# A change to a kernel

A Trainium2 kernel in raw Bass. Each change is traced through the code before it is run; then its result is given, and at the end why.

## The inputs

From the reference program:

~~~python
D_MODEL = 1024
BATCH = 1
SEQ = 256
DEPTH = 2
GRID_W = 64
CTX_LEN = 256
EPS = 1e-6
FOURIER_HEADS = 4
FOURIER_HEAD_DIM = D_MODEL // 8
FOURIER_WIDTH = FOURIER_HEADS * FOURIER_HEAD_DIM
HEAD_DIM = 64
N_Q_HEADS = (D_MODEL // 2) // HEAD_DIM
N_KV_HEADS = 2
GQA_GROUP = N_Q_HEADS // N_KV_HEADS
ATTN_WIDTH = N_Q_HEADS * HEAD_DIM
KV_WIDTH = N_KV_HEADS * HEAD_DIM
Q_END = FOURIER_WIDTH + ATTN_WIDTH
IN_WIDTH = Q_END + 2 * KV_WIDTH
MIX_WIDTH = FOURIER_WIDTH + ATTN_WIDTH
WINDOW = 128
BLOCK = 128
ROPE_THETA = 10000.0
POOL_WINDOWS = (2, 4, 8, 16)
POOL_GROUP = D_MODEL // len(POOL_WINDOWS)
FFN_HIDDEN = ((-(-8 * D_MODEL // 3)) + 255) // 256 * 256
N_EVEN = (DEPTH + 1) // 2
N_ODD = DEPTH // 2
DEPTH_2 = 1
DN_HEADS = 8
DN_HEAD_DIM = 128
DN_W = DN_HEADS * DN_HEAD_DIM
DN_CONV = 4
DN_CHUNK = 64
NSA_HEADS = 16
NSA_GROUPS = 4
NSA_REP = NSA_HEADS // NSA_GROUPS
NSA_HEAD_DIM = 64
NSA_W = NSA_HEADS * NSA_HEAD_DIM
NSA_KV_W = NSA_GROUPS * NSA_HEAD_DIM
NEG = -1e30
def setup_inputs(seed=0):
    out = dict(first_inputs(seed))
    for name, value in second_inputs(seed + 1).items():
        if name != "x":
            out[name + "_2"] = value
    return out
def setup_inputs(seed=0):
    import zlib
    import numpy as np
    out = dict(_drawn_inputs(seed))
    spreads = {}
    factors = {'ctx': 2.927,
     'norm_mix_g': 3.026,
     'attn_sink': 64.0,
     'norm_mix_2': 4.391,
     'dn_out_norm_2': 8.0,
     'nsa_q_norm_2': 8.0,
     'nsa_k_norm_cmp_2': 200.0,
     'nsa_k_norm_slc_2': 92.262,
     'nsa_k_norm_win_2': 34.4,
     'cmp_pos_k_2': 8.0,
     'cmp_pos_v_2': 29.736,
     'norm_mlp_2': 12.586}
    for name, (base, spread) in spreads.items():
        noise = np.random.default_rng([zlib.crc32(name.encode()), seed]).standard_normal(out[name].shape)
        drawn = base * np.exp(spread * noise) if base else spread * noise
        out[name] = __import__('jax').numpy.asarray(drawn.astype(out[name].dtype))
    for name, factor in factors.items():
        out[name] = (out[name] * factor).astype(out[name].dtype)
    return out
~~~

## The kernel

This version passes the check below. Parts that the changes do not touch are left out, as marked.

~~~python
from contextlib import ExitStack
import numpy as np
import concourse.bass as bass
from concourse import mybir
F32 = mybir.dt.float32
F32R = mybir.dt.float32r
ALU = mybir.AluOpType
ACT = mybir.ActivationFunctionType
AX = mybir.AxisListType.X
D = 1024
T = 256
KT = 8
EPS = 1e-6
NH0 = 22
NH2 = 32
# ... lines 16 to 27 left out
    def add(name, n, size=SLOT, split=True, first=0):
# ... lines 29 to 104 left out
    def up(self, *steps):
        self.n += 1
        for s in steps:
            assert self.value.setdefault(s, self.n) == self.n, s
        return self.sem, 1
# ... lines 110 to 113 left out
    def at(self, *step):
        step = step[0] if len(step) == 1 else step
        return self.sem, self.value[step] if self.counted else 0
# ... lines 117 to 119 left out
    def wait_ge(self, sem, value):
        if self.seen.get(id(sem), 0) < value:
            self.seen[id(sem)] = value
            self.eng.wait_ge(sem, value)
# ... lines 124 to 132 left out
    def take(self, *until):
        i = self.n % self.count
        self.n += 1
        before, self.until[i] = self.until[i], until
        return i, before
class Flow:
# ... lines 139 to 178 left out
    def take(self, name, ahead=AHEAD):
        n = self.unit
        c, o, size = UNITS[n]
        assert PLAN[c][0] == name, (name, PLAN[c])
        if o == 0:
            assert c == self.chunk, (name, c, self.chunk)
            self.chunk += 1
        self.unit += 1
        new = self.split_to(n)
        for k in range(n + 1, min(n + ahead + 1, len(UNITS))):
            if k >= self.split:
                if self.uheld[k % NUNIT] or not self.may_load(UNITS[k][0]):
                    break
                new += self.split_to(k)
        self.fetch()
        return n, new
# ... lines 195 to 203 left out
    def done(self, n):
        self.uheld[n % NUNIT] = False
# ... lines 206 to 211 left out
    slot_of, earlier = [], []
# ... lines 213 to 236 left out
NORMS = ("mix0", "ctx", "ffn0", "mix1", "ffn1", "fin", "mix2", "mlp2")
HALVES = (slice(0, 64), slice(64, 128))
# ... lines 239 to 241 left out
def program(nc, a):
    ctx = ExitStack()
    with ctx:
# ... lines 245 to 249 left out
        def sem(name):
            return ctx.enter_context(nc.semaphore(name))
        def scope():
            area.append(ExitStack())
        def close():
            area.pop().close()
# ... lines 256 to 261 stand in the diff
        s_col, s_con0, s_x, s_c, s_ctx, s_con1, s_con2 = [sem(f"s_in{i}") for i in range(7)]
        s_out = sem("s_out")
        ring = sb("ring", [128, NSLOT, SLOT])
        whi = sb("whi", [128, NUNIT, UNIT], F32R)
        wlo = sb("wlo", [128, NUNIT, UNIT], F32R)
        col = sb("col", [128, NCOLS])
# ... lines 268 to 271 left out
        sq = sb("sq", [128, KT, T])
# ... lines 273 to 376 left out
        hh2 = sb("hh2", [128, NH2, T], F32R)
        hl2 = sb("hl2", [128, NH2, T], F32R)
        close()
        def K(name, lo=0, hi=None):
            i, s, e = CON[name]
            return con[i][:, s + lo:(e if hi is None else s + hi)]
        def C(name, lo=0, hi=None):
# ... lines 384 to 387 left out
        def flat(ap):
            return ap.rearrange("p a t -> p (a t)")
        def chunk(c):
# ... lines 391 to 393 left out
            if region(c) == 2:
                return (flat(qk[:, 0:8, :]), vtm[:, :, :, :].rearrange("p h t d -> p (h t d)"))[s - NSLOT][:, 0:size]
# ... lines 396 to 398 left out
        def unit_of(n):
            c, o, size = UNITS[n]
            return chunk(c)[:, o:o + size], whi[:, n % NUNIT, 0:size], wlo[:, n % NUNIT, 0:size]
        def lo_done(n):
            return lo_dve.at(n)
        ones, ident = K("ones"), K("ident")
# ... lines 405 to 407 left out
        fTrow = flat(fT[0:2, :, :])
        erg = Msb[:, :, :].rearrange("p n c -> p (n c)")[:, 0:1536].rearrange("p (n c) -> p n c", n=4)
        Ebuf, rg = erg[:, 0:2, :], erg[:, 2:4, :]
        Mq = flat(R1[:, 0:12, :]).rearrange("p (h c) -> p h c", h=8)
        Wc = flat(R1[:, 12:16, :]).rearrange("p (h c) -> p h c", h=8)
        Wb = flat(R1[:, 16:24, :]).rearrange("p (n c) -> p n c", n=16)
        XY = flat(qk[:, 0:8, :]).rearrange("p (n z c i) -> p n z c i", n=4, z=2, c=4)
        Ys = flat(qk[:, 8:16, :]).rearrange("p (n c) -> p n c", n=16)
# ... lines 416 to 421 stand in the diff
            return ps[:, 0:T].rearrange("p (c i) -> p c i", c=4)
        def heads4(ps):
            return ps[:, :].rearrange("p (n c) -> p n c", n=4)
        bank_of, act_tmp, dve_tmp = {}, {}, {}
        def ps_of(step):
            return bank[bank_of.get(step, 0)]
# ... lines 428 to 431 left out
        def tensor_program(te):
            P, F = Waiter(te), Flow()
            turn, until_of = {}, {}
            def take(of, step, *until):
                b = of[turn.get(of, 0) % len(of)]
                turn[of] = turn.get(of, 0) + 1
                for mark, s in until_of.get(b, ()):
                    P.wait_ge(*mark.at(s))
                until_of[b] = until
                bank_of[step] = b
                return bank[b]
            def mm3(out, wh, wl, rh, rl, start, stop, skip=False):
                te.matmul(out, wh, rh, start=start, stop=False, skip_group_check=skip)
                te.matmul(out, wh, rl, start=False, stop=False, skip_group_check=skip)
                return te.matmul(out, wl, rh, start=False, stop=stop, skip_group_check=skip)
            def product(n, rh, rl, ready, out):
                _, hi, lo = unit_of(n)
                P.wait_ge(*lo_done(n))
                for k in range(KT):
                    P.wait_ge(*dve.at(ready, k))
                    c = slice(k * 128, (k + 1) * 128)
                    end = mm3(out, hi[:, c], lo[:, c], rh[:, k, :], rl[:, k, :], k == 0, k == KT - 1)
                F.done(n)
# ... lines 455 to 459 left out
            def mean_square(norm, k):
                if k == 0:
                    for t in range(2):
                        take(RA, ("ms", norm, t), (act, ("sd", norm)))
                P.wait_ge(*act.at("sq", norm, k))
                for t in range(2):
                    end = te.matmul(ps_of(("ms", norm, t))[:, t:t + 1], sq[:, k, t * 128:(t + 1) * 128], ones[:, 0:1], start=k == 0, stop=k == KT - 1)
# ... lines 467 to 487 stand in the diff
                    for t in range(2):
                        end = te.matmul(banks[i][:, t:t + 1], src[:, k, t * 128:(t + 1) * 128], ones[:, 0:1],
                                        start=first and t == 0, stop=last, skip_group_check=True)
                    return end
                P.wait_ge(*pool.at("sum", "fin", KT - 2))
                part(0, 0, sq, True, False)
                P.wait_ge(*pool.at("sum", "mix2", KT - 2))
                part(1, 0, z8, True, False)
                idle(1)
                P.wait_ge(*act.at("sq", "fin", KT - 1))
                part(0, KT - 1, sq, False, True).then_inc(*pe.up(("ms", "fin")))
                P.wait_ge(*act.at("sq", "mix2", KT - 1))
                part(1, KT - 1, z8, False, True).then_inc(*pe.up(("ms", "mix2")))
                idle(1)
            def spread(norm, slot=None):
                ps = take(RO, ("spread", norm), (dve, ("used", norm)))
                idle(2 * (norm not in ("mix0", "ctx", "fin")))
                P.wait_ge(*dve.at("rs", norm))
                for t in range(2):
                    end = te.matmul(ps[:, t * 128:(t + 1) * 128], columns(dev[:, NORMS.index(norm) if slot is None else slot, t:t + 1]), ident, start=True, stop=True)
# ... lines 508 to 514 stand in the diff
                for u in us:
                    P.wait_ge(*lo_done(u))
                for k in range(KT):
                    c = slice(k * 128, (k + 1) * 128)
                    P.wait_ge(*act.at("xh", norm, k))
                    for u, (out, clear) in zip(us, outs):
                        _, hi, lo = unit_of(u)
                        te.matmul(out, hi[:, c], xh[:, k, :], start=clear and k == 0, stop=False, skip_group_check=True)
                        te.matmul(out, lo[:, c], xh[:, k, :], start=False, stop=False, skip_group_check=True)
                    P.wait_ge(*dve.at(norm, k))
                    for u, (out, _), step in zip(us, outs, steps):
                        _, hi, _ = unit_of(u)
                        end = te.matmul(out, hi[:, c], xl[:, k, :], start=False, stop=k == KT - 1, skip_group_check=True)
                        if k == KT - 1:
                            end.then_inc(*pe.up(step, ("unit", u)))
                for u in us:
                    F.done(u)
                settle(xh)
            for e in range(2):
                take(RG, ("row", e), (act, ("row", e)))
# ... lines 535 to 565 left out
            for n in range(4):
                u, _ = F.take("mixin")
                ps = take(RG, ("q", n), (act, ("qraw", n)))
                product(u, xh, xl, "mix0", ps[:, 0:T]).then_inc(*pe.up(("q", n), ("unit", u)))
# ... lines 570 to 576 left out
            for j in range(4):
                u, _ = F.take("mixin")
                ps = take(RG, ("f", j), (act, ("f", j)))
                product(u, xh, xl, "mix0", ps[:, 0:T]).then_inc(*pe.up(("f", j), ("unit", u)))
# ... lines 581 to 586 left out
            product(u, xch, xcl, "ctx", ps[:, 0:T]).then_inc(*pe.up("kc", ("unit", u)))
            rotate(4)
            u, _ = F.take("mixin")
            _, hi, lo = unit_of(u)
            P.wait_ge(*lo_done(u))
            for e, (rh, rl) in enumerate(((xh, xl), (xch, xcl))):
                for t in range(2):
# ... lines 594 to 598 left out
                    end.then_inc(*pe.up(("v", e, t), ("unit", u)) if (e, t) == (1, 1) else pe.up(("v", e, t)))
# ... lines 600 to 663 left out
            for j in range(8):
                u, _ = F.take("mixout")
                ps = take(RG, ("mo", j), (dve, ("h", "ffn0", j)))
                product(u, ah, al, "a", ps[:, 0:T]).then_inc(*pe.up(("mo", j), ("unit", u)))
# ... lines 668 to 670 left out
            def swiglu(layer, norm, after):
# ... lines 672 to 676 left out
                for j in range(NH0):
# ... lines 678 to 680 left out
                    for e in range(2 if j else 0):
                        u, _ = F.take(f"w13_{layer}")
                        product(u, xh, xl, norm, ps[:, e * T:(e + 1) * T]).then_inc(*pe.up(("up", layer, j, e), ("unit", u)))
# ... lines 684 to 689 left out
                for j in range(8):
                    ps = take(RG, ("down", layer, j), (dve, ("h", after, j)))
                    for k in range(NH0):
                        if n % 8 == 0:
                            u, _ = F.take(f"w2_{layer}")
                            _, hi, lo = unit_of(u)
                            P.wait_ge(*lo_done(u))
# ... lines 697 to 699 left out
                        steps = [("unit", u)] * (n % 8 == 7) + [("down", layer, j)] * (k == NH0 - 1)
                        if steps:
                            end.then_inc(*pe.up(*steps))
# ... lines 703 to 717 left out
            for g in range(4):
                if g % 2 == 0:
# ... lines 720 to 722 left out
                    _, hi, lo = unit_of(u)
                    P.wait_ge(*lo_done(u))
                for t in range(2):
# ... lines 726 to 731 left out
                    end.then_inc(*pe.up(("z", g, t), ("unit", u)) if g % 2 and t else pe.up(("z", g, t)))
# ... lines 733 to 752 left out
            def gates():
                u, _ = F.take("tm0")
                _, hi, lo = unit_of(u)
                P.wait_ge(*lo_done(u))
# ... lines 757 to 760 left out
                end.then_inc(*pe.up("gtT", ("unit", u)))
# ... lines 762 to 785 left out
            def f1(j):
                u, _ = F.take("f1")
                ps = take(RG, ("f1", j), (act, ("f1", j)))
                product(u, xh, xl, "mix2", ps[:, 0:T]).then_inc(*pe.up(("f1", j), ("unit", u)))
# ... lines 790 to 882 left out
            def values2(e):
                two = [take(RG, ("vsw", e, t), (act, ("vsw", e, t))) for t in range(2)]
                for k in range(KT):
                    if k % 4 == 0:
                        u, _ = F.take("tm1")
                        _, hi, lo = unit_of(u)
                        P.wait_ge(*lo_done(u))
# ... lines 890 to 893 left out
                    if k % 4 == 3:
                        end.then_inc(*pe.up(("unit", u), ("vsw", e)) if k == 7 else pe.up(("unit", u)))
# ... lines 896 to 955 left out
            for s, j in enumerate(F2):
# ... lines 957 to 960 left out
                product(u, xh, xl, "mix2", ps[:, 0:T]).then_inc(*pe.up(("f2", j), ("unit", u)))
# ... lines 962 to 965 left out
            def fill_z(j):
                u, _ = F.take("f3")
                ps = take(RO, ("zz", j), (dve, ("zz", j)))
                product(u, xh, xl, "mix2", ps[:, 0:T]).then_inc(*pe.up(("zz", j), ("unit", u)))
            def gated(name, j, rh, rl, ready, of):
                ps = take(of, (name, j), (dve, (name, j)))
                u, _ = F.take(name)
                product(u, xh, xl, "mix2", ps[:, 0:T]).then_inc(*pe.up((name, j, 0), ("unit", u)))
                u, _ = F.take(name)
                product(u, rh, rl, ready, ps[:, T:2 * T]).then_inc(*pe.up((name, j, 1), ("unit", u)))
# ... lines 976 to 987 left out
            def decay(hd):
# ... lines 989 to 993 left out
                te.matmul(ps[:, T:384], K("mgt"), r[:, T:384], start=True, stop=True, skip_group_check=True).then_inc(*pe.up(("decay", hd)))
# ... lines 995 to 1096 left out
            for p2 in range(4):
                fill((1, 1, 2, 2)[p2])
                ps = take(RA, ("odb", p2), (dve, ("on2", p2)))
                P.wait_ge(*dve.at("odrs"))
                for e in range(2):
                    for t in range(2):
                        o = e * T + t * 128
                        end = te.matmul(ps[:, o:o + 128], columns(odev[:, t, 2 * p2 + e:2 * p2 + e + 1]), ident, start=True, stop=True)
                end.then_inc(*pe.up(("odb", p2)))
            settle(xh)
            for j in range(8):
                gated("gd", j, odh, odl, "od_", RG)
            pe.note(("x", "mix2"))
            for j in range(8):
                u, _ = F.take("wout2")
                ps = take(RG, ("res", j), (dve, ("h", "mlp2", j)))
                product(u, mxh, mxl, "mx", ps[:, 0:T]).then_inc(*pe.up(("res", j), ("unit", u)))
                if j == 0:
                    settle(mxh)
            mean_square_rest("mlp2")
# ... lines 1117 to 1122 stand in the diff
                u, _ = F.take("up")
                ps = take(RG, ("mup", j), (act, ("mup", j)))
# ... lines 1125 to 1147 stand in the diff
            temps = Turns(3)
            def temp(step, *until):
                i, before = temps.take(*until)
                for mark, s in before:
                    A.wait_ge(*mark.at(s))
                act_tmp[step] = i
                return tmp[:, i, :]
            def split(units):
                for n in units:
                    x, hi, _ = unit_of(n)
                    A.wait_ge(*landed(UNITS[n][0]))
                    if n >= NUNIT:
                        A.wait_ge(*pe.at("unit", n - NUNIT))
                    sc.activation(hi, x, ACT.Copy).then_inc(*hi_done.up(n))
            def weights(name, ahead=AHEAD):
                n, new = F.take(name, ahead)
                split(new)
                F.done(n)
# ... lines 1166 to 1170 left out
            def square(norm, k, src, landed_, free):
# ... lines 1172 to 1177 left out
                sc.activation(sq[:, k, :], src[:, k, :], ACT.Square).then_inc(*act.up(("sq", norm, k)))
            def deviation(norm):
                d = dev[:, NORMS.index(norm), :]
                A.wait_ge(*pe.at("ms", norm))
                if norm in ("mix0", "ctx", "mix2"):
                    for t in range(2):
                        sc.activation(d[:, t:t + 1], ps_of(("ms", norm, t))[:, t:t + 1], ACT.Sqrt, bias=C("eps"), scale=1.0 / D).then_inc(*act.up(*[("sd", norm)] * t))
                else:
                    sc.activation(d, ps_of(("ms", norm, 0))[:, 0:2], ACT.Sqrt, bias=C("eps"), scale=1.0 / D).then_inc(*act.up(("sd", norm)))
            def upper(norm, shift, hi, free=None):
                if free:
                    A.wait_ge(*pe.at(free))
                for k in range(KT):
                    A.wait_ge(*dve.at("r", norm, k))
                    r = tv_of((norm, k))
                    if shift is not None:
                        sc.activation(hi[:, k, :], r, ACT.Identity, bias=shift[:, k:k + 1]).then_inc(*act.up(("xh", norm, k)))
                    else:
                        sc.activation(hi[:, k, :], r, ACT.Copy).then_inc(*act.up(("xh", norm, k)))
# ... lines 1197 to 1210 left out
            for e in range(2):
                A.wait_ge(*pe.at("ada0", 3))
                sc.activation(fTrow[:, e * 512:(e + 1) * 512], ps_of(("row", e))[0:2, :], ACT.Copy).then_inc(*act.up(("row", e)))
# ... lines 1214 to 1219 left out
            def turned_raw(n):
                A.wait_ge(*pe.at("q", n))
                sc.activation(temp(("qraw", n), (dve, ("rotated", n)), (dve, ("q", n))), ps_of(("q", n))[:, 0:T], ACT.Copy).then_inc(*act.up(("qraw", n)))
# ... lines 1223 to 1228 left out
            for j in range(4):
                weights("mixin")
                A.wait_ge(*pe.at("f", j))
                sc.activation(fT[:, j, :], ps_of(("f", j))[:, 0:T], ACT.Copy).then_inc(*act.up(("f", j)))
# ... lines 1233 to 1237 left out
            sc.activation(kT[:, 1, :], ps_of("kc")[:, 0:T], ACT.Copy).then_inc(*act.up("kc"))
            weights("mixin")
            for e in range(2):
                for t in range(2):
                    A.wait_ge(*pe.at("v", e, t))
                    sc.activation(v0[:, e, t, :], ps_of(("v", e, t))[:, 0:128], ACT.Copy).then_inc(*act.up(("v", e, t)))
            c_dft = F.raw("dft")
            for i in range(N0 + 3):
# ... lines 1246 to 1253 left out
                if 0 <= i - 1 < 4:
                    A.wait_ge(*pe.at("fo", i - 1))
                    sc.activation(ah[:, i - 1, :], ps_of(("fo", i - 1))[:, 0:T], ACT.Copy).then_inc(*act.up(("ah", i - 1)))
                    if i == 4:
                        F.used(c_dft)
                if i < 4:
                    for t in range(2):
                        A.wait_ge(*pe.at("g", i, t))
                        sc.activation(temp(("g", i, t), (pe, ("fo", i))), ps_of(("g", i, t))[:, 0:T], ACT.Copy).then_inc(*act.up(("g", i, t)))
                if 0 <= i - 2 < N0:
# ... lines 1264 to 1267 left out
                    for u in range(2):
                        A.wait_ge(*pe.at("pt", i - 2, u))
                        sc.activation(PTs[:, (i - 2) % 2, u, :], ps_of(("pt", i - 2, u))[:, :], ACT.Copy).then_inc(*act.up(("pt", i - 2, u)))
                if 0 <= i - 3 < N0:
                    j, t = PAIRS0[i - 3]
                    if t == 1:
                        A.wait_ge(*pe.at("pv", i - 3))
                        sc.activation(ah[:, 4 + j, :], ps_of(("o", j))[:, 0:T], ACT.Copy).then_inc(*act.up(("ah", 4 + j)))
# ... lines 1276 to 1285 left out
            def swiglu(layer, norm, after, free, ahead):
# ... lines 1287 to 1294 left out
                def store(j):
# ... lines 1296 to 1299 left out
                    sc.activation(hh[:, j, :], ta_of(("silu", layer, j)), ACT.Copy).then_inc(*act.up(("hh", layer, j)))
# ... lines 1301 to 1311 left out
                for j in range(8):
# ... lines 1313 to 1319 left out
                    if layer == 1:
                        A.wait_ge(*pe.at("poolm"))
                        sc.activation(z8[:, j, :], h[:, j, :], ACT.Square, scale=C("fg")[:, j:j + 1]).then_inc(*act.up(("sq", "mix2", j)))
# ... lines 1323 to 1325 left out
            for g in range(4):
# ... lines 1327 to 1330 left out
                for t in range(2):
                    A.wait_ge(*pe.at("z", g, t))
                    sc.activation(z8[:, 2 * g + t, :], ps_of(("z", g, t))[:, 0:T], ACT.Copy).then_inc(*act.up(("z", g, t)))
# ... lines 1334 to 1350 left out
            def gates():
                weights("tm0")
                A.wait_ge(*pe.at("gtT"))
                sc.activation(temp("gtT", (pe, "gt"))[0:64, :], ps_of("gtT")[0:64, 0:T], ACT.Copy).then_inc(*act.up("gtT"))
# ... lines 1355 to 1366 left out
            def f1_deviation(j):
# ... lines 1368 to 1370 left out
                sc.activation(flat(hdev[:, j // 2 % 2, :, :]), ps_of(("hs", j))[:, 0:8], ACT.Sqrt, bias=C("eps"), scale=1.0 / 64).then_inc(*act.up(("hsd", j)))
            def f1(j):
# ... lines 1373 to 1379 left out
                if j >= 12:
                    sc.activation(kcv[:, j - 12, :], ps, ACT.Copy).then_inc(*act.up(("f1", j)))
                    split(ahead)
                    return
                if j < 4:
                    A.wait_ge(*pe.at("ms", "mix2"))
                else:
                    A.wait_ge(*pe.at("hs", (j - 4) // 2 * 2 + 1))
                sc.activation(sq[:, j % 4, :], ps, ACT.Square).then_inc(*act.up(("f1sq", j)))
                dst = nq[:, j, :] if j < 8 else ksw[:, j - 8, :]
                sc.activation(dst, ps, ACT.Copy).then_inc(*act.up(("f1", j)))
                split(ahead)
            def hidden(e):
# ... lines 1393 to 1397 left out
                sc.activation(hrow[:, :], ps_of(("hidden", e))[:, 0:128], ACT.Copy).then_inc(*act.up(("hidden", e)))
# ... lines 1399 to 1410 left out
            def cmp_turn(t):
                A.wait_ge(*pe.at("ptc", t))
                sc.activation(ptc[:, :, t, :], ps_of(("ptc", t))[:, :].rearrange("p (g q) -> p g q", g=4), ACT.Copy).then_inc(*act.up(("ptc", t)))
# ... lines 1414 to 1422 left out
            def attn_tail(i):
                if 0 <= i - 2 < N2:
                    if i - 2 >= 2:
                        A.wait_ge(*pe.at("npv", i - 4))
                    for u in range(2):
                        A.wait_ge(*pe.at("npt", i - 2, u))
                        sc.activation(pt2[:, i % 2, u, :], ps_of(("npt", i - 2, u))[:, 0:384], ACT.Copy).then_inc(*act.up(("npt", i - 2, u)))
                if 0 <= i - 3 < N2:
                    aa, r, e = PAIRS2[i - 3]
                    j = aa * 4 + r
                    if e == 1:
                        A.wait_ge(*pe.at("npv", i - 3))
                        sc.activation(onh[:, j, :], ps_of(("no", j))[:, 0:T], ACT.Copy).then_inc(*act.up(("onh", j)))
            def values2(e):
# ... lines 1437 to 1439 left out
                for t in range(2):
                    sc.activation(vsw[:, e, t, :], ps_of(("vsw", e, t))[:, 0:T], ACT.Copy).then_inc(*act.up(("vsw", e, t)))
# ... lines 1442 to 1473 left out
            def f2_later(s):
# ... lines 1475 to 1485 left out
                if 0 <= s - 1 < 24:
# ... lines 1487 to 1490 left out
                    if j < 16:
# ... lines 1492 to 1494 left out
                        sc.activation(sq[:, j % 8, :], src, ACT.Square).then_inc(*act.up(("qksq", j)))
# ... lines 1496 to 1539 left out
            for i, (lv, n) in enumerate(LEVELS):
# ... lines 1541 to 1545 left out
                if lv < 6:
                    sc.activation(Msb[:, n, 0:T], ps_of(("lup", lv, n))[:, 0:T], ACT.Copy).then_inc(*act.up(("M", lv, n)))
                else:
                    sc.activation(Msb[64:128, n, 0:T], ps_of(("lup", lv, n))[64:128, 0:T], ACT.Copy, scale=-1.0).then_inc(*act.up(("M", lv, n)))
# ... lines 1550 to 1564 left out
            for j in range(8):
# ... lines 1566 to 1569 left out
                sc.activation(odh[:, j, :], z8b[:, j, :], ACT.Copy).then_inc(*act.up(("odh", j)))
            def mixed(j):
                A.wait_ge(*dve.at("mix", j))
                sc.activation(mxh[:, j, :], ta_of(("gd", j)), ACT.Copy).then_inc(*act.up(("mxh", j)))
# ... lines 1574 to 1578 left out
            for j in range(8):
# ... lines 1580 to 1582 left out
                square("mlp2", j, h, dve.at("h", "mlp2", j), ("ms", "mix2"))
# ... lines 1584 to 1587 left out
            deviation("mlp2")
            split(ahead)
            upper("mlp2", None, xh, ("x", "mix2"))
            def store(j):
# ... lines 1592 to 1594 left out
                    A.wait_ge(*dve.at("block2"))
                sc.activation(hh2[:, j, :], ta_of(("relu", j)), ACT.Copy).then_inc(*act.up(("mhh", j)))
            for j in range(NH2):
                weights("up")
                if j > 0:
                    store(j - 1)
# ... lines 1601 to 1611 stand in the diff
            temps = Turns(3)
            def temp(step, until):
                i, before = temps.take((dve, until))
                for mark, s in before:
                    V.wait_ge(*mark.at(s))
                dve_tmp[step] = i
                return tmp[:, 3 + i, :]
            def split(units):
                for n in units:
                    x, hi, lo = unit_of(n)
                    V.wait_ge(*hi_done.at(n))
                    ve.tensor_tensor(lo, x, hi.bitcast(F32), ALU.subtract).then_inc(*lo_dve.up(n))
            def weights(name, ahead=AHEAD):
                n, new = F.take(name, ahead)
                split(new)
                F.done(n)
            def next_weights(name):
                n, new = F.take(name)
                split([m for m in new if m <= n])
                F.done(n)
                return [m for m in new if m > n]
            def inverse_deviation(norm):
                d = dev[:, NORMS.index(norm), :]
                V.wait_ge(*act.at("sd", norm))
                ve.reciprocal(d, d).then_inc(*dve.up(("rs", norm)))
            def apply(norm, src, scale, shift, hi, lo):
# ... lines 1638 to 1640 left out
                for k in range(KT + 1):
# ... lines 1642 to 1644 left out
                    if k > 0:
                        V.wait_ge(*act.at("xh", norm, k - 1))
                        x, y = tv_of((norm, k - 1)), hi[:, k - 1, :].bitcast(F32)
                        if shift is not None:
                            ve.scalar_tensor_tensor(lo[:, k - 1, :], x, shift[:, k - 1:k], y, ALU.add, ALU.subtract).then_inc(*dve.up((norm, k - 1)))
                        else:
                            ve.tensor_tensor(lo[:, k - 1, :], x, y, ALU.subtract).then_inc(*dve.up((norm, k - 1)))
# ... lines 1652 to 1791 left out
                    ve.tensor_tensor(r, r, ps_of(("up", layer, j))[:, T:2 * T], ALU.mult).then_inc(*dve.up(("prod", layer, j)))
# ... lines 1793 to 1813 left out
            ve.tensor_tensor(gcol[:, :], mods[:, 1, 16:24], C("ps"), ALU.mult).then_inc(*dve.up("gcol"))
# ... lines 1815 to 1830 left out
            V.wait_ge(*pe.at("ms", "fin"))
            ve.tensor_scalar(da, ps_of(("ms", "fin", 0))[:, 0:2], 1.0 / D, EPS, ALU.mult, ALU.add).then_inc(*dve.up())
# ... lines 1833 to 1835 left out
            V.wait_ge(*pe.at("ms", "mix2"))
            ve.tensor_tensor(db, ps_of(("ms", "mix2", 0))[:, 0:2], ra, ALU.mult).then_inc(*dve.up("finvar"))
            V.wait_ge(*act.at("finsd"))
            ve.reciprocal(flat(dev[:, 5:7, :]), flat(dev[:, 5:7, :])).then_inc(*dve.up(("rs", "fin")))
# ... lines 1840 to 1924 left out
            def compressed_keys():
# ... lines 1926 to 1937 left out
                ve.scalar_tensor_tensor(flat(kcn[:, :, :]), ps_of("kcmp")[:, 0:60], C("knc"), r, ALU.mult, ALU.mult).then_inc(*dve.up("kcn"))
# ... lines 1939 to 1943 left out
            def compressed_values2():
                V.wait_ge(*pe.at("vcmp"))
                ve.tensor_copy(flat(vcx[:, :, :]), ps_of("vcmp")[:, 0:T]).then_inc(*dve.up("vcx"))
# ... lines 1947 to 2185 left out
            ve.scalar_tensor_tensor(flat(odev[:, :, :]), ps_of("odss")[:, 0:16], 1.0 / 128, flat(qsum[:, :, :]), ALU.mult, ALU.add).then_inc(*dve.up("odvar"))
            fill()
            ve.tensor_scalar(ongain[:, :], C("on"), 0.5, None, ALU.mult).then_inc(*dve.up("ongain"))
            for p2 in range(4):
                o2 = flat(z8b[:, 2 * p2:2 * p2 + 2, :])
                if p2 == 0:
                    V.wait_ge(*act.at("odsd"))
                    ve.reciprocal(flat(odev[:, :, :]), flat(odev[:, :, :])).then_inc(*dve.up("odrs"))
# ... lines 2194 to 2219 left out
            for j in range(8):
# ... lines 2221 to 2223 left out
                residual("mlp2", j, "res", 0.5)
# ... lines 2225 to 2228 left out
            inverse_deviation("mlp2")
            apply("mlp2", h, C("nmlp"), None, xh, xl)
            split(ahead)
            def store(j):
# ... lines 2233 to 2236 left out
                ve.tensor_tensor(hl2[:, j, :], ta_of(("relu", j)), hh2[:, j, :].bitcast(F32), ALU.subtract).then_inc(*dve.up(("mhid", j)))
            for j in range(NH2):
                weights("up")
                if j > 0:
                    store(j - 1)
                r = ta_of(("relu", j))
# ... lines 2243 to 2253 stand in the diff
                G.wait_ge(*pe.at(before))
                G.wait_ge(*act.at(before))
                G.wait_ge(*dve.at(before))
            def sums(norm):
                for k in range(1, KT - 1):
                    G.wait_ge(*act.at("sq", norm, k))
                    if k > 1:
                        G.wait_ge(*pool.at("sum", norm, k - 1))
                    gp.tensor_tensor(sq[:, 0, :], sq[:, 0, :], sq[:, k, :], ALU.add).then_inc(*pool.up(("sum", norm, k)))
            for i in range(N0):
# ... lines 2264 to 2269 left out
                gp.tensor_tensor(dg0[:, i % 2, :, :], ident.unsqueeze(1).to_broadcast([128, 2, 128]), total, ALU.mult).then_inc(*pool.up(("dg0", i)))
            for norm in ("ffn0", "mix1", "ffn1"):
                sums(norm)
            for k in range(1, KT - 1):
                for norm, src in (("fin", sq), ("mix2", z8)):
                    G.wait_ge(*act.at("sq", norm, k))
# ... lines 2276 to 2284 left out
            for i in range(N2):
# ... lines 2286 to 2289 left out
                gp.tensor_tensor(dg2[:, i % 2, :, :], ident.unsqueeze(1).to_broadcast([128, 4, 128]), x, ALU.mult).then_inc(*pool.up(("dg2", i)))
# ... lines 2291 to 2318 left out
        def sync_program(sp):
            S = Waiter(sp)
            def consumed(c):
                name, i, _, split = PLAN[c]
                if split:
                    S.wait_ge(*lo_done(LAST_UNIT[c]))
                elif name == "ada0":
                    S.wait_ge(*pe.at("ada0", i))
                elif name in ("adaT0", "adaT1"):
                    S.wait_ge(*dve.at("ada", int(name[-1]), 2 * i + 1))
                elif name == "dft":
                    S.wait_ge(*pe.at("fo", 3))
                elif name == "poolm":
                    S.wait_ge(*pe.at("poolm"))
                else:
                    S.wait_ge(*pe.at("cw1", i))
            def load(c):
# ... lines 2336 to 2339 left out
                if SLOT_OF[c] >= NSLOT and region(c) != region(before):
                    bar = ("layer0", "block1", "block2")[region(c) - 1]
                    for mark in (pe, act, dve):
                        S.wait_ge(*mark.at(bar))
                sp.dma_start(chunk(c), a[name][i]).then_inc(s_slot[SLOT_OF[c]], 16)
            sp.dma_start(cB[:, :, :], a["crow"]).then_inc(s_c, 16)
            for c in range(len(PLAN)):
                if c == 8:
                    sp.dma_start(ctxr[:, :, :], a["ctxT"]).then_inc(s_ctx, 16)
# ... lines 2349 to 2354 stand in the diff
        for walk, _ in engines:
            walk(Nothing())
        close()
        for mark in marks:
            mark.restart()
        block = ctx.enter_context(nc.Block())
# ... lines 2361 to 2375 left out
def pack(w, order=None):
    k, n = w.shape
    t = w.reshape(k // 128, 128, n // 128, 128).transpose(2, 0, 1, 3)
    return chunked(t if order is None else t[order])
# ... lines 2380 to 2432 left out
    end = np.arange(15) * 16 + 31
# ... lines 2434 to 2453 left out
    sc = 1.0 / np.sqrt(256.0 * 128)
    cn, sn = np.cos(a2) * sc, -np.sin(a2) * sc
    return np.concatenate([np.cos(a1), np.sin(a1), cn[:128], cn[128:], sn[:128], sn[128:]], 1).astype(np.float32)
def pool_tables():
    out = np.zeros((4, 128, 2, 256), np.float32)
    t = np.arange(256)
    for g, w in enumerate((2, 4, 8, 16)):
        lo, hi = np.clip(t - w // 2, 0, 256), np.clip(t + w // 2, 0, 256)
# ... lines 2462 to 2464 left out
def layout(i):
# ... lines 2466 to 2473 left out
    r["mixin"] = pack(np.concatenate([w[:, :512], w[:, 512:1024][:, perm], w[:, 1024:]], 1), [4, 5, 6, 7, 0, 1, 2, 3, 8, 9])
    w = f["mix_out_w"][0]
    r["mixout"] = pack(np.concatenate([w[:512], w[512:][perm]], 0))
    for l in range(2):
        r[f"w13_{l}"] = turns([f["ffn_w1"][l], f["ffn_w3"][l]])
        r[f"w2_{l}"] = pack(f["ffn_w2"][l])
    r["poolw"] = np.stack([kmajor(f["pool_w"][0, g]) for g in range(4)], 1).reshape(1, 128, 2048)
    r["poolm"] = pool_tables().transpose(1, 0, 2, 3).reshape(1, 128, 2048)
# ... lines 2482 to 2485 left out
    r["f1"] = pack(np.concatenate([cut(4112, 1024)[:, perm2], cut(5648, 256), cut(6160, 256), cut(5136, 256), cut(5392, 256)], 1),
                   [12, 13, 14, 15, *range(12)])
    r["f2"] = pack(cut(0, 3072), [*range(8, 16), *range(8), *range(16, 24)])
    r["f3"] = pack(cut(3072, 1024))
    r["tm0"] = kmajor(np.concatenate([cut(4096, 16), cut(6672, 48)], 1)).reshape(1, 128, 512)
    r["tm1"] = np.stack([kmajor(cut(5904, 256)), kmajor(cut(6416, 256))]).reshape(2, 128, 2048)
# ... lines 2492 to 2498 stand in the diff
        cw.append(np.concatenate([x, x], 1))
    r["cw1"] = np.stack(cw).reshape(4, 128, 2048)
    cols = np.zeros((128, NCOLS), np.float32)
    def put(name, v):
        s, e = COLS[name]
        cols[:, s:e] = v
    two = lambda v: np.concatenate([v, v], 0)
    every = lambda v: np.broadcast_to(v[None], (128, v.shape[0]))
    put("c", np.stack([feature(f["c"][0]), feature(f["c_ctx"])], 2).reshape(128, 16))
# ... lines 2508 to 2515 left out
    put("conv", f["dn_conv_2"][0].reshape(4, 24, 128).transpose(2, 1, 0).reshape(128, 96))
# ... lines 2517 to 2532 left out
    return {k: np.ascontiguousarray(v, dtype=np.float32) for k, v in r.items()}
def kernel(**inputs):
    import concourse.bacc as bacc
    from concourse.bass_utils import run_bass_kernel_spmd
    nc = bacc.Bacc("TRN2", target_bir_lowering=False, num_devices=1)
    arrays = layout(inputs)
# ... lines 2539 to 2546 stand in the diff
~~~

## The check

Each version is built for the chip and then run in the instruction-level simulator with its race detector on. The run must end, and the outputs must be finite and agree with the reference within bounds. A version can fail by a data race, a semaphore race, a deadlock, NaN or inf, wrong values, a read of memory that it has not written, or a refusal by the build. The simulator fills memory that was never written with NaN and refuses most reads of bytes that still belong to an earlier tile.

## Change 1, to the kernel above

~~~diff
--- before.py
+++ after.py
@@ -256,6 +256,7 @@
         bank = [ctx.enter_context(nc.psum_tensor(f"bank{i}", [128, 512], F32)) for i in range(8)]
         RG, RO, RA = (0, 1, 2), (3, 7), (4, 5, 6)
         RGS, RAS = (0, 1), (2, 4, 5, 6)
+        DOWN, LAST = ((4, 5), (0, 1)), (6,)
         pe, act, dve, pool = Mark(sem("s_pe")), Mark(sem("s_act")), Mark(sem("s_dve")), Mark(sem("s_pool"))
         hi_done, lo_dve = Mark(sem("s_hi")), Mark(sem("s_lo_dve"))
         s_slot = [sem(f"s_slot{i}") for i in range(NS)]
@@ -416,6 +417,7 @@
         Wl = flat(sq[:, 0:4, :]).rearrange("p (n c) -> p n c", n=16)
         us = qk[:, 0:8, :].rearrange("p h (t d) -> p h t d", t=2)
         sq3 = R1[:, 16:22, :].rearrange("p (n e) t -> p n (e t)", n=3)
+        outs = flat(sq).rearrange("p (f t c) -> p f t c", f=2, t=2)
         def four(z, n):
             return z[:, 4 * n:4 * n + 4, :]
         def blocks4(ps):
@@ -467,21 +469,32 @@
                 if k == KT - 1:
                     end.then_inc(*pe.up(("ms", norm)))
             idles = iter(range(100))
+            spare = [RA]
             def idle(n):
                 for _ in range(n):
-                    ps = take(RA, ("idle", next(idles)))
+                    ps = take(spare[0], ("idle", next(idles)))
                     te.matmul(ps[:, 0:T], ident, con[0][:, 0:T], start=True, stop=True)
             def mean_square_rest(norm):
-                ps = take(RA, ("ms", norm, 0), (act, ("sd", norm)))
+                ps = take(RA if norm != "mlp2" else LAST, ("ms", norm, 0), (act, ("sd", norm)))
                 bank_of[("ms", norm, 1)] = bank_of[("ms", norm, 0)]
                 P.wait_ge(*pool.at("sum", norm, KT - 2))
                 for t in range(2):
                     te.matmul(ps[:, t:t + 1], sq[:, 0, t * 128:(t + 1) * 128], ones[:, 0:1], start=t == 0, stop=False, skip_group_check=True)
-                idle(2)
+                if norm == "mlp2":
+                    spare[0] = (2,)
+                    down_begin(0)
+                else:
+                    idle(2)
                 P.wait_ge(*act.at("sq", norm, KT - 1))
                 for t in range(2):
                     end = te.matmul(ps[:, t:t + 1], sq[:, KT - 1, t * 128:(t + 1) * 128], ones[:, 0:1], start=False, stop=True, skip_group_check=True)
                 end.then_inc(*pe.up(("ms", norm)))
+            def down_begin(f):
+                for t in range(2):
+                    ps = take(DOWN[f][t:t + 1], ("mdown", f, t), (act, ("out", f, t)), (dve, ("out", f, t)))
+                    for j in range(4):
+                        P.wait_ge(*dve.at("h", "mlp2", 4 * f + j))
+                        te.transpose(ps[:, j * 128:(j + 1) * 128], h[:, 4 * f + j, t * 128:(t + 1) * 128], ident)
             def mean_squares_last():
                 banks = [take(RA, ("ms", norm, 0), (dve, "finvar")) for norm in ("fin", "mix2")]
                 def part(i, k, src, first, last):
@@ -508,7 +521,7 @@
                 end.then_inc(*pe.up(("spread", norm)))
                 idle(2 * (norm not in ("mix0", "ctx", "fin")))
             def settle(x):
-                ps = take(RA, ("idle", next(idles)))
+                ps = take(spare[0], ("idle", next(idles)))
                 te.matmul(ps[:, 0:64], x[:, 2, 0:128], x[:, 0, 0:64], start=True, stop=True)
             def opening(name, norm, outs, steps):
                 us = [F.take(name)[0] for _ in outs]
@@ -1117,6 +1130,7 @@
             pe.note("block2")
             spread("mlp2")
             F.past(len(PLAN))
+            spare[0] = LAST
             up01 = [take(RG, ("mup", j), (act, ("mup", j)))[:, 0:T] for j in range(2)]
             opening("up", "mlp2", [(ps, True) for ps in up01], [("mup", j) for j in range(2)])
             for j in range(2, NH2):
@@ -1125,23 +1139,27 @@
                 product(u, xh, xl, "mlp2", ps[:, 0:T]).then_inc(*pe.up(("mup", j), ("unit", u)))
                 if j in (2, 5, 9, 14, 20, 26):
                     settle(xh)
-            n = 0
-            for j in range(8):
-                ps = take(RG, ("mdown", j), (dve, ("out", j)))
-                for k in range(NH2):
-                    if n % 8 == 0:
-                        u, _ = F.take("down")
-                        _, hi, lo = unit_of(u)
-                        P.wait_ge(*lo_done(u))
-                    P.wait_ge(*dve.at("mhid", k))
-                    c = slice((n % 8) * 128, (n % 8 + 1) * 128)
-                    end = mm3(ps[:, 0:T], hi[:, c], lo[:, c], hh2[:, k, :], hl2[:, k, :], k == 0, k == NH2 - 1)
-                    if n % 8 == 7:
-                        end.then_inc(*pe.up(("unit", u), ("mdown", j)) if k == NH2 - 1 else pe.up(("unit", u)))
-                        F.done(u)
-                    n += 1
-                if j in (0, 3):
-                    settle(hh2)
+            for f in range(2):
+                if f == 1:
+                    down_begin(1)
+                for kk in range(0, NH2, 2):
+                    u, _ = F.take("down")
+                    _, hi, lo = unit_of(u)
+                    P.wait_ge(*lo_done(u))
+                    order = [(k, t) for k in (kk, kk + 1) for t in range(2)]
+                    if kk == NH2 - 2:
+                        order.sort(key=lambda kt: kt[1])
+                    for k, t in order:
+                        P.wait_ge(*dve.at("mhid", k))
+                        q, c = slice(t * 128, (t + 1) * 128), slice((k - kk) * 512, (k - kk + 1) * 512)
+                        ps = ps_of(("mdown", f, t))
+                        te.matmul(ps[:, :], hh2[:, k, q], hi[:, c], start=False, stop=False, skip_group_check=True)
+                        te.matmul(ps[:, :], hh2[:, k, q], lo[:, c], start=False, stop=False, skip_group_check=True)
+                        end = te.matmul(ps[:, :], hl2[:, k, q], hi[:, c], start=False, stop=k == NH2 - 1, skip_group_check=True)
+                        steps = [("mdown", f, t)] * (k == NH2 - 1) + [("unit", u)] * ((k, t) == (kk + 1, 1))
+                        if steps:
+                            end.then_inc(*pe.up(*steps))
+                    F.done(u)
             assert F.chunk == len(PLAN) and F.unit == len(UNITS)
         def scalar_program(sc):
             A, F = Waiter(sc), Flow()
@@ -1601,11 +1619,16 @@
                 A.wait_ge(*pe.at("mup", j))
                 sc.activation(temp(("relu", j), (dve, ("mhid", j))), ps_of(("mup", j))[:, 0:T], ACT.Relu).then_inc(*act.up(("mup", j)))
             store(NH2 - 1)
-            for j in range(8):
-                for k in range(4):
+            for f in range(2):
+                for k in range(16):
                     weights("down")
-                A.wait_ge(*dve.at("out", j))
-                sc.dma_start(a["out"][:, j, :], h[:, j, :]).then_inc(s_out, 16)
+                for t in range(2):
+                    A.wait_ge(*pe.at("mdown", f, t))
+                    A.wait_ge(*pe.at("ms", "mlp2"))
+                    o = outs[:, f, t, 0:256]
+                    sc.activation(o, ps_of(("mdown", f, t))[:, 0:256], ACT.Copy).then_inc(*act.up(("out", f, t)))
+                    A.wait_ge(*act.at("out", f, t))
+                    sc.dma_start(a["out"][t, :, f * 512:f * 512 + 256], o).then_inc(s_out, 16)
             A.wait_ge(s_out, 128)
         def vector_program(ve):
             V, F = Waiter(ve), Flow()
@@ -2243,11 +2266,13 @@
                 V.wait_ge(*act.at("mup", j))
                 ve.tensor_tensor(r, r, r, ALU.mult).then_inc(*dve.up(("mprod", j)))
             store(NH2 - 1)
-            for j in range(8):
-                for k in range(4):
+            for f in range(2):
+                for k in range(16):
                     weights("down")
-                V.wait_ge(*pe.at("mdown", j))
-                ve.tensor_tensor(h[:, j, :], h[:, j, :], ps_of(("mdown", j))[:, 0:T], ALU.add).then_inc(*dve.up(("out", j)))
+                for t in range(2):
+                    V.wait_ge(*pe.at("mdown", f, t))
+                    V.wait_ge(*pe.at("ms", "mlp2"))
+                    ve.tensor_copy(outs[:, f, t, 256:512], ps_of(("mdown", f, t))[:, 256:512]).then_inc(*dve.up(("out", f, t)))
         def gpsimd_program(gp):
             G = Waiter(gp)
             def regions(before):
@@ -2349,6 +2374,10 @@
                 if c == 13:
                     sp.dma_start(con[1][:, :], a["con1"]).then_inc(s_con1, 16)
                 load(c)
+            for f in range(2):
+                for t in range(2):
+                    S.wait_ge(*dve.at("out", f, t))
+                    sp.dma_start(a["out"][t, :, f * 512 + 256:f * 512 + 512], outs[:, f, t, 256:512]).then_inc(s_out, 16)
         engines = ((tensor_program, nc.tensor), (scalar_program, nc.scalar), (vector_program, nc.vector),
                    (gpsimd_program, nc.gpsimd), (sync_program, nc.sync))
         marks = (pe, act, dve, pool, hi_done, lo_dve)
@@ -2492,7 +2521,8 @@
     r["gd"] = turns([cut(6720, 1024), f["w_proj_dn_2"][0]])
     r["gn"] = turns([cut(7744, 1024), f["w_proj_nsa_2"][0][perm2]])
     r["wout2"] = pack(f["w_out_2"][0])
-    r["up"], r["down"] = pack(f["w_up_2"][0]), pack(f["w_down_2"][0])
+    r["up"] = pack(f["w_up_2"][0])
+    r["down"] = f["w_down_2"][0].reshape(8, 4, 128, 2, 512).transpose(3, 0, 2, 1, 4).reshape(16, 128, 2048)
     cw = []
     for n in ("cmp_w1_k_2", "cmp_w1_v_2"):
         x = f[n][0].reshape(2, 16, 64, 128).transpose(0, 2, 1, 3)
@@ -2539,8 +2569,7 @@
     a = {}
     for name, v in arrays.items():
         a[name] = nc.dram_tensor("in_" + name, v.shape, F32, kind="ExternalInput").ap()
-    a["out"] = nc.dram_tensor("out_xT", (128, 8, 256), F32, kind="ExternalOutput").ap()
+    a["out"] = nc.dram_tensor("out_x", (2, 128, 1024), F32, kind="ExternalOutput").ap()
     program(nc, a)
     r = run_bass_kernel_spmd(nc, [{"in_" + k: v for k, v in arrays.items()}], core_ids=[0])
-    got = r.results[0]["out_xT"]
-    return np.ascontiguousarray(got.transpose(2, 1, 0).reshape(1, 256, 1024))
+    return np.ascontiguousarray(r.results[0]["out_x"].reshape(1, 256, 1024))
~~~

### Trace

1. The hunks, in order.
- Bank sets: `DOWN, LAST = ((4, 5), (0, 1)), (6,)`.
- `outs` is a view of `sq`, 128 x (2, 2, 512) = 2048 floats, exactly 8 x 256.
- `spare` picks the bank for `idle` and `settle`. `mean_square_rest("mlp2")` uses bank 6, switches idles to bank 2 and calls `down_begin(0)`.
- `down_begin(f)` transposes four 128 x 128 blocks of `h` into each of two banks.
- After `spread("mlp2")`, `spare[0] = LAST`.
- The down product gives token-major outputs, with `hh2`/`hl2` stationary, `hi`/`lo` moving 512 wide, and every `start=False`.
- ACT copies columns 0:256 of each bank and stores them. DVE copies 256:512, and SP stores them.
- `down` is repacked. The output becomes (2, 128, 1024).

2. Bank turns. Is anything overwritten early? `take` records `until` per bank, while turns are per tuple. `take(LAST, ...)` stores (act, ("sd","mlp2")) on bank 6, so the first `settle(xh)` after `spare[0] = LAST` waits for ACT's Sqrt read. `take((4,), ("mdown",0,0), ...)` waits for bank 4's former user and then holds it for `out`. Later idles go to bank 2, and bank 2's old `until`, a ("h","mlp2",j), is met by the residual adds. Nothing later in the printed lines takes bank 4 or 5. Banks 0 and 1 for f=1 wait for (act, ("mup", j)). Each `until` is honoured.

3. Do the new waits form a cycle? `down_begin(0)` waits for dve ("h","mlp2",0..3). The wait above it, pool ("sum","mlp2",6), already implies squares of h 1..6. DVE writes h from `res` products issued earlier on PE. `down_begin(1)` waits for h 4..7, long finished. No cycle appears.

4. Weight layout. Row index = 8 x 4 x 128 and column = 2 x 512. After the transpose (3,0,2,1,4), the chunk is f*8 + c, and inside it four k blocks of 512 lie side by side. A unit is 1024 floats, so it has two k blocks: kk=0 takes k=0 at 0:512 and k=1 at 512:1024; kk=30 takes k=30 and 31. There are 16 units per f and 32 in all, matching `for k in range(16): weights("down")` twice. Before it was 8 x 4 = 32. The size is 16 x 128 x 2048, equal to 4096 x 1024.

5. Product shapes. lhsT = `hh2[:, k, q]`, 128 x 128. rhs = `hi[:, c]`, 128 x 512. The output is [128 tokens, 512 features], 2 KiB, one bank. The two operands are both F32R, as before with the roles exchanged. That is legal by size.

6. Semaphore steps. For kk=0 the order is (0,0),(0,1),(1,0),(1,1), and the unit mark sits on (1,1). For kk=30 the sorted order is (30,0),(31,0),(30,1),(31,1). ("mdown",f,0) sits on (31,0), and ("mdown",f,1) with the unit on (31,1). Each step is raised once. PE matmuls complete in program order, so ("mdown",f,0) covers the earlier matmuls of that bank.

7. What adds the residual? The removed DVE line added `h[:, j, :]` to the product. Now only the PSUM content left by `te.transpose(ps[:, j * 128:(j + 1) * 128], h[...], ident)` holds it, and the product must accumulate on it. The first trip is f=0, t=0, bank 4:
- j=0 writes columns 0:128, j=1 128:256, j=2 256:384, j=3 384:512.
- The call passes no start flag. A transpose is a matmul that forms a complete group by itself, and its ordinary form carries the first flag.
- The Trainium skill's PSUM page says that a first matmul clears the written bits, not the data, of the whole 2 KiB bank over the quadrants it writes, and then sets those of its own columns.
- So j=1 clears the bits of 0:128, j=2 those of 0:256, j=3 those of 0:384. The data remain, and the bits are set only in 384:512.

8. The next matmul into bank 4 is `te.matmul(ps[:, :], hh2[:, 0, q], hi[:, c], start=False, ...)` over 0:512. Where the bit is clear it overwrites. Columns 0:384 lose h, and 384:512 add to it. Later matmuls accumulate everywhere. Other code in the kernel guards this: `start=t == 0` in `mean_square_rest` starts once per bank. Here no such argument is given. The same happens for banks 5, 0 and 1. Three quarters of the output would be the down product without the residual: finite but wrong. The default flag of the transpose is not printed; only a default that leaves the bits alone would save it, and then stale bits from the bank's previous user would matter instead.

9. ACT and DVE reading one bank. ACT reads `[:, 0:256]` and DVE `[:, 256:512]` of the same bank after the same mark ("mdown",f,t). Nothing orders one against the other. The Trainium skill's PSUM page counts read against read in the same bank and quadrant as a collision on the chip. Whether the detector reports two disjoint reads cannot be seen here. They touch no common byte and neither writes, so as an ordinary data race it is absent. This stays a possible second fault.

10. `outs` over `sq`. The last readers of `sq` are the mlp2 sums on GpSimd and the PE mean squares. Both writers wait for pe ("ms","mlp2"), and PE had waited for the pool sum and the last square. ACT's and DVE's halves are disjoint. SP waits for dve ("out",f,t), and ACT waits for its own mark before the DMA. That is ordered.

11. Output completion. Four ACT stores and four SP stores, 16 each, make 128, the value of `A.wait_ge(s_out, 128)`. Addresses: `a["out"][t, :, f*512...]` has partition = token, so the reshape to (1,256,1024) is right.

12. Weighing. The build, waits, layout and stores close. The decisive suspicion is the four self-starting transposes in one bank followed by `start=False` matmuls, which drops the residual in 384 of each 512 columns on every schedule. The shared bank read by ACT and DVE is less certain in the simulator and ranks below. The forecast is wrong values.

Verdict before the run: it gives wrong values (chance of passing: 27 in 100).

### Result

The version failed with a data race.

~~~text
PsumBankConflict: PSUM bank conflict (core 0): Activation READ(bank4) and the earlier DVE READ(bank4) both use PSUM bank 4, partitions 0-31, and nothing orders them: the earlier instruction is DVE instruction #1470 and engine Activation is only synchronized with DVE instructions through #1466.
Prior Instruction I-14368 : DVE TensorCopy wait:S[s_pe]>=593 out=[dt.float32@sb_sq_set+256:[[2048, 128], [1, 256]]] in=[dt.float32@bank4_set+256:[[512, 128], [1, 256]]]  update:S[s_dve]++1
Current Instruction I-11909 : ACT Activation wait:S[s_pe]>=593 out=[dt.float32@sb_sq_set:[[2048, 128], [1, 256]]] in=[dt.float32@bank4_set:[[512, 128], [1, 256]], 0, 1, 0] func=ActivationFunctionType.Copy  update:S[s_act]++1
~~~

## Trying a fix

Step 9 found this pair: in bank 4, the earlier `TensorCopy` (DVE #1470) reads from offset 256 and the `Activation` from 0. Both wait only for `s_pe` 593, while ACT knows DVE through #1466. One DVE wait on `act.at("out", f, t)` orders all four banks.

~~~diff
--- before.py
+++ after.py
@@ -2273,4 +2273,5 @@
                     V.wait_ge(*pe.at("mdown", f, t))
                     V.wait_ge(*pe.at("ms", "mlp2"))
+                    V.wait_ge(*act.at("out", f, t))
                     ve.tensor_copy(outs[:, f, t, 256:512], ps_of(("mdown", f, t))[:, 256:512]).then_inc(*dve.up(("out", f, t)))
         def gpsimd_program(gp):
~~~

DVE now reads each bank only after ACT's copy of it has completed. ACT's copy waits for PE marks and never for DVE's copy, and DVE has split all of that half's weights before it waits, so no cycle arises. The main risk is the fault of step 8: if each transpose starts its own group, the `start=False` products overwrite most of the residual, and wrong values appear now that the conflict is gone. Chance of passing: 57 in 100.

The patched version gave wrong values.

~~~text
output 0 (1, 256, 1024): relative error 7.128e-02 (under 2e-2 is asked for); farthest at (0, 3, 636): -205.79580688476562 for -279.54888916015625
~~~

### A second try, on top of the first

The run shows the conflict of the first try gone and the fault of step 8, hidden behind it, now showing. Element (0, 3, 636) belongs to f=1, t=0, bank 0: 636 - 512 = 124, so block j=0, written first of the four transposes. The values are finite and that one is off by about 73.75, which fits a lost residual. Each `te.transpose` gives no start argument and likely starts its own group, so the later ones clear the written bits of the earlier columns. The first product, with `start=False` over all 512 columns, then overwrites columns 0:384. The residual must enter each bank as one open group that is started once. A matmul by `ident` forms the same block and takes `start=j == 0`; this belongs in `down_begin`, which serves all four banks.

~~~diff
--- before.py
+++ after.py
@@ -495,5 +495,5 @@
                     for j in range(4):
                         P.wait_ge(*dve.at("h", "mlp2", 4 * f + j))
-                        te.transpose(ps[:, j * 128:(j + 1) * 128], h[:, 4 * f + j, t * 128:(t + 1) * 128], ident)
+                        te.matmul(ps[:, j * 128:(j + 1) * 128], h[:, 4 * f + j, t * 128:(t + 1) * 128], ident, start=j == 0, stop=False, skip_group_check=True)
             def mean_squares_last():
                 banks = [take(RA, ("ms", norm, 0), (dve, "finvar")) for norm in ("fin", "mix2")]
~~~

The j=0 matmul clears the bank's bits once and sets those of columns 0:128; j=1 to 3 find clear bits, overwrite and set theirs. All 512 columns then hold the residual with bits set, so every product adds. The operand order gives h transposed, as `spread` does with `ident`. Remaining risks are a rounding of h in the fp32 matmul and a rule on operand types within a group; both look small. Chance of passing: 88 in 100.

The patched version passed the check.

The runs confirm both faults: the added wait cleared the conflict, and starting each bank's group once restored the values; the patched version was not run on a chip. The default flag of `te.transpose` stays an inference that the two runs fit. The patch cures both faults. It gives up the overlap of the two copies of one bank, and the transpose itself, whose place an fp32 matmul by `ident` takes.

## Why change 1 failed

The deciding rule is the Trainium skill's, on its PSUM page: two engines may not use one bank in one quadrant at once, even for two reads of disjoint columns. Before the change only DVE read the down products out of their banks.

The second fault falls under the same page's rule on written bits: a start clears those of the whole bank in the quadrants it writes, and a product without start overwrites where they are clear. Before the change each product started at `k == 0`, and DVE added `h` afterwards, so nothing rested on bits left from before the product's own first matmul.

A chip would probably be harmed by the conflict too. The same page reports ScalarE-read with VectorE-read on one bank and quadrant, at disjoint columns as well, as `PSUM_COLLISION`, status 1004, mostly with wrong data. This kernel was not run on a chip. One semaphore value releases both copies, so overlap is likely.

The trace in hindsight. Step 9 had the exact pair and kept it only as "a possible second fault": "They touch no common byte and neither writes, so as an ordinary data race it is absent". It weighed the pair by bytes instead of by bank, although the page it cited rules out read against read. With no `act`/`dve` wait between the two copies, that was enough to rank this first.

Steps 7 and 8 rested on an unprinted default, "its ordinary form carries the first flag", and the runs fit them, though they do not show which columns lost `h`. With the conflict gone the values were wrong, and the patched version, which passes `start=j == 0`, has right ones. Both faults were real, but step 12 ranked them in the wrong order, and its forecast of wrong values was false for this run: the conflict stopped it before any value was compared.

To carry over. When a change splits the evacuation of a PSUM bank between ScalarE and VectorE, check for a wait between the two engines on that bank and quadrant, even where both only read and their columns are disjoint. When products are to add onto data that matmuls placed in several pieces in the same quadrants of a bank, check that only the first piece starts the group.
